# A change to a kernel

A Trainium2 kernel in Tile for eight cores. Each change is traced through the code before it is run; then its result is given, and at the end why.

## The inputs

From the reference program:

~~~python
D_MODEL = 1024
BATCH = 1
SEQ = 512
DEPTH = 1
HEAD_DIM = 128
DSA_HEADS = 4
MOBA_HEADS = 4
IDX_HEADS = 8
IDX_DIM = 64
DSA_TOPK_MAX = 256
MOBA_BLOCK = 256
MOBA_TOPK = 3
D_FF = -(-8 * D_MODEL // 768) * 256
ROPE_THETA = 10000.0
EPS = 1e-6
NEG = -1e30
DSA_Q_BLOCK = 128
MOBA_Q_BLOCK = 32
DSA_W = DSA_HEADS * HEAD_DIM
MOBA_W = MOBA_HEADS * HEAD_DIM
IN_SIZES = (DSA_W, DSA_W, DSA_W, IDX_HEADS * IDX_DIM, IDX_DIM, IDX_HEADS,
            MOBA_W, MOBA_W, MOBA_W, D_MODEL, D_MODEL)
IN_W = sum(IN_SIZES)
N_MOD = 6
kernel_name = "hybrid_dsa_moba_gated_block"
_drawn_inputs = setup_float32
def setup_float32(seed: int = 0) -> dict:
    key = jax.random.key(0)
    ks = jax.random.split(key, 16)
    f32 = jnp.float32
    def w(k, shape, fan_in):
        return jax.random.normal(k, shape, f32) * fan_in ** -0.5
    def gain(k, shape):
        return 1.0 + 0.02 * jax.random.normal(k, shape, f32)
    return {
        "x": jax.random.normal(ks[0], (BATCH, SEQ, D_MODEL), f32),
        "c": jax.random.normal(ks[1], (BATCH, D_MODEL), f32),
        "w_mod": w(ks[2], (DEPTH, D_MODEL, N_MOD * D_MODEL), D_MODEL),
        "b_mod": 0.02 * jax.random.normal(ks[3], (DEPTH, N_MOD * D_MODEL), f32),
        "g_mix_norm": gain(ks[4], (DEPTH, D_MODEL)),
        "g_ffn_norm": gain(ks[5], (DEPTH, D_MODEL)),
        "w_in": w(ks[6], (DEPTH, D_MODEL, IN_W), D_MODEL),
        "g_q_dsa": gain(ks[7], (DEPTH, HEAD_DIM)),
        "g_k_dsa": gain(ks[8], (DEPTH, HEAD_DIM)),
        "g_q_moba": gain(ks[9], (DEPTH, HEAD_DIM)),
        "g_k_moba": gain(ks[10], (DEPTH, HEAD_DIM)),
        "w_br_dsa": w(ks[11], (DEPTH, DSA_W, D_MODEL), DSA_W),
        "w_br_moba": w(ks[12], (DEPTH, MOBA_W, D_MODEL), MOBA_W),
        "w_out": w(ks[13], (DEPTH, D_MODEL, D_MODEL), D_MODEL),
        "w_gate_up": w(ks[14], (DEPTH, D_MODEL, 2 * D_FF), D_MODEL),
        "w_down": w(ks[15], (DEPTH, D_FF, D_MODEL), D_FF),
    }
def setup_float32(seed=0):
    import zlib
    import numpy as np
    out = dict(_drawn_inputs(seed))
    spreads = {}
    factors = {'g_mix_norm': 7.535,
     'g_ffn_norm': 4.032,
     'g_q_dsa': 8.0,
     'g_k_dsa': 8.0,
     'g_q_moba': 8.0,
     'g_k_moba': 8.0}
    for name, (base, spread) in spreads.items():
        noise = np.random.default_rng([zlib.crc32(name.encode()), seed]).standard_normal(out[name].shape)
        drawn = base * np.exp(spread * noise) if base else spread * noise
        out[name] = __import__('jax').numpy.asarray(drawn.astype(out[name].dtype))
    for name, factor in factors.items():
        out[name] = (out[name] * factor).astype(out[name].dtype)
    return out
def setup_inputs():
    return {k: jnp.asarray(v).astype(jnp.bfloat16) for k, v in setup_float32(0).items()}
~~~

## The kernel

This version passes the check below.

~~~python
import numpy as np
import ml_dtypes
import concourse.bass as bass
from concourse import mybir
BF = mybir.dt.bfloat16
F32 = mybir.dt.float32
ALU = mybir.AluOpType
AF = mybir.ActivationFunctionType
AX = mybir.AxisListType
RG = [list(range(8))]
NEG = -1e30
EPS = 1e-6
S, D = 512, 1024
def input_shard_spec():
    return {}
def _rope(dim):
    inv = np.float32(10000.0) ** (-np.arange(0, dim, 2, dtype=np.float32) / np.float32(dim))
    ang = np.arange(S, dtype=np.float32)[:, None] * inv[None, :].astype(np.float32)
    return np.cos(ang).astype(np.float32), np.sin(ang).astype(np.float32)
def _consts():
    ch, sh = _rope(128)
    ci, si = _rope(64)
    rope = np.stack([ch.reshape(4, 128, 64), sh.reshape(4, 128, 64)]).transpose(2, 1, 0, 3).astype(np.float32)
    ir = np.zeros((8, 128, 2, 64), np.float32)
    cm = np.zeros((8, 128, 256), np.float32)
    sel = np.zeros((8, 128, 4, 128), np.float32)
    fl = np.zeros((8, 128, 8), np.float32)
    f2 = np.zeros((8, 2, 128), np.float32)
    for r in range(8):
        rows = slice(64 * r, 64 * r + 64)
        for g in range(2):
            ir[r, 64 * g:64 * g + 64, 0] = np.concatenate([ci[rows], ci[rows]], 1)
            ir[r, 64 * g:64 * g + 64, 1] = np.concatenate([-si[rows], si[rows]], 1)
        for half in range(2):
            for i in range(64):
                q = 64 * r + i
                key = half * 256 + np.arange(256)
                cm[r, half * 64 + i] = np.where(key <= q, np.float32(-1e-30) * key, NEG)
        if r < 4:
            for half in range(2):
                for par in range(2):
                    for i in range(64):
                        sel[r, half * 64 + i, half * 2 + par, par * 64 + i] = 1.0
        f2[r, 0 if r < 4 else 1] = 1.0
        fl[r, :, r] = 1.0
    tri = np.where(np.arange(128)[None, :] <= np.arange(128)[:, None], 0.0, NEG)
    bf = ml_dtypes.bfloat16
    matb = np.stack([np.eye(128), tri], axis=1).astype(bf)
    return rope, ir, matb, cm, sel.astype(bf), fl, f2.astype(bf)
def kernel(tc, ins, outs):
    nc = tc.nc
    with tc.sbuf_pool(name="sb", bufs=1) as sb, tc.psum_pool(name="ps", bufs=1) as pp:
        _body(tc, nc, ins, outs[0], sb, pp)
def _body(tc, nc, ins, out, sb, pp):
    V, A, G, T, SY = nc.vector, nc.scalar, nc.gpsimd, nc.tensor, nc.sync
    rope_c, ir_c, matb_c, cm_c, sel_c, fl_c, f2_c = _consts()
    rope_d = nc.inline_tensor(rope_c, name="rope_tab")
    ir_d = nc.inline_tensor(ir_c, name="ir_tab")
    matb_d = nc.inline_tensor(matb_c, name="matb_tab")
    cm_d = nc.inline_tensor(cm_c, name="cm_tab")
    sel_d = nc.inline_tensor(sel_c, name="sel_tab")
    fl_d = nc.inline_tensor(fl_c, name="fl_tab")
    f2_d = nc.inline_tensor(f2_c, name="f2_tab")
    pid = nc.partition_id()
    TAGS = {"wgu": "widx", "wd": "wqkv", "m1": "hf", "m2": "rope", "x1a": "cg", "x1": "sg"}
    def st(shape, dt, name):
        return sb.tile(list(shape), dt, name=name, tag=TAGS.get(name, name))
    def rot(shape, dt, name, bufs):
        return sb.tile(list(shape), dt, name=name, tag=name, bufs=bufs)
    NB = {"q": 4, "l": 2, "c": 2}
    def ps(tag, dt=F32, n=512, name="ps"):
        return pp.tile([128, n], dt, name=name, tag=tag, bufs=NB[tag])
    w_in = ins["w_in"][0].rearrange("(k p) n -> p k n", p=128)
    w_mod = ins["w_mod"][0].rearrange("(k p) n -> p k n", p=128)
    w_gu = ins["w_gate_up"][0].rearrange("(k p) n -> p k n", p=128)
    mod1f = st([128, 8, 2], F32, "mod1f")
    mod2f = st([128, 8, 4], F32, "mod2f")
    Hh = st([128, 8, 8, 64], BF, "Hh")
    Hl = st([128, 8, 8, 64], BF, "Hl")
    kk = st([128, 8, 2, 64], BF, "kk")
    gr = st([128, 2, 8, 64], BF, "gr")
    ma = st([128, 8, 256], BF, "ma")
    orr = st([128, 8, 64], BF, "orr")
    H2 = st([128, 8, 8, 64], BF, "H2")
    X1 = st([128, 8, 64], F32, "X1")
    ar2 = st([128, 8, S], BF, "ar2")
    AR = [t[:].rearrange("p a b c -> p a (b c)") for t in (Hh, Hl)] + [ar2[:]]
    OUT = H2[:].rearrange("p a b c -> p (a b c)").rearrange("p (j r c) -> p j r c", j=4, r=8)
    recv = [mod1f, mod2f, Hh, Hl, kk, gr, ma, orr, H2, X1, ar2]
    small = st([24, 128], BF, "small")
    for i, nm in enumerate(("c", "g_mix_norm", "g_ffn_norm")):
        SY.dma_start(out=small[8 * i:8 * i + 8, :], in_=ins[nm][0].rearrange("(k p) -> k p", p=128))
    matb = st([128, 2, 128], BF, "matb")
    SY.dma_start(out=matb[:], in_=matb_d[:, :, :])
    xo = st([64, D], BF, "xo")
    A.dma_start(out=xo[:], in_=ins["x"][0][bass.ds(pid * 64, 64), :])
    gqk = st([2, 256], BF, "gqk")
    for i, nm in enumerate(("g_q_dsa", "g_q_moba", "g_k_dsa", "g_k_moba")):
        A.dma_start(out=gqk[i % 2:i % 2 + 1, 128 * (i // 2):128 * (i // 2) + 128], in_=ins[nm][:, :])
    f2 = st([2, 128], BF, "f2")
    A.dma_start(out=f2[:], in_=f2_d[bass.ds(pid, 1), :, :].rearrange("a p s -> p (a s)"))
    wm1 = st([128, 8, 256], BF, "wm1")
    SY.dma_start(out=wm1[:], in_=w_mod[:, :, bass.ds(pid * 256, 256)])
    bm = st([1, 768], BF, "bm")
    SY.dma_start(out=bm[:, 0:256], in_=ins["b_mod"][:, bass.ds(pid * 256, 256)])
    SY.dma_start(out=bm[:, 256:768], in_=ins["b_mod"][:, bass.ds(pid * 512 + 2048, 512)])
    ir = st([128, 2, 64], F32, "ir")
    SY.dma_start(out=ir[:], in_=ir_d[bass.ds(pid, 1), :, :, :].rearrange("a p s c -> p (a s) c"))
    widx = st([128, 8, 584], BF, "widx")
    SY.dma_start(out=widx[:], in_=w_in[:, :, 1536:2120])
    rope = st([128, 4, 2, 64], F32, "rope")
    SY.dma_start(out=rope[:], in_=rope_d[:, :, :, :])
    cm = st([128, 256], F32, "cm")
    SY.dma_start(out=cm[:], in_=cm_d[bass.ds(pid, 1), :, :].rearrange("a p s -> p (a s)"))
    hoff = pid * 128 + (pid // 4) * 1608
    wqkv = st([128, 8, 3, 128], BF, "wqkv")
    for i in range(3):
        SY.dma_start(out=wqkv[:, :, i, :], in_=w_in[:, :, bass.ds(hoff + 512 * i, 128)])
    sel = st([128, 4, 128], BF, "sel")
    SY.dma_start(out=sel[:], in_=sel_d[bass.ds(pid, 1), :, :, :].rearrange("a p s c -> p (a s) c"))
    fl = st([128, 8], F32, "fl")
    SY.dma_start(out=fl[:], in_=fl_d[bass.ds(pid, 1), :, :].rearrange("a p s -> p (a s)"))
    wg = st([128, 2, 8, 128], BF, "wg")
    wm2 = st([128, 8, 512], BF, "wm2")
    wbr = st([128, 8, D], BF, "wbr")
    wo = st([128, 8, D], BF, "wo")
    def gate(tiles, src):
        for t in tiles:
            A.copy(t, src)
    def load_mid():
        for i in range(2):
            SY.dma_start(out=wg[:, i, :, :], in_=w_in[:, :, bass.ds(pid * 128 + (3656 + 1024 * i), 128)])
        for i in range(2):
            SY.dma_start(out=wm2[:, 4 * i:4 * i + 4, :], in_=w_mod[:, 4 * i:4 * i + 4, bass.ds(pid * 512 + 2048, 512)])
        for i, nm in enumerate(("w_br_dsa", "w_br_moba")):
            v = ins[nm][0].rearrange("(k p) n -> p k n", p=128)
            for j in range(2):
                SY.dma_start(out=wbr[:, 4 * i + 2 * j:4 * i + 2 * j + 2, :], in_=v[:, 2 * j:2 * j + 2, :])
        v = ins["w_out"][0].rearrange("(k p) n -> p k n", p=128)
        for i in range(4):
            SY.dma_start(out=wo[:, 2 * i:2 * i + 2, :], in_=v[:, 2 * i:2 * i + 2, :])
    def load_late(wgu, wd):
        for i in range(2):
            SY.dma_start(out=wgu[:, i, :, :], in_=w_gu[:, :, bass.ds(pid * 352 + 2816 * i, 352)])
        wdv = ins["w_down"][0].rearrange("(r q) n -> q r n", q=352)
        for m in range(3):
            n = 128 if m < 2 else 96
            SY.dma_start(out=wd[0:n, m, :, :], in_=wdv[m * 128:m * 128 + n, :, bass.ds(pid * 128, 128)])
    I32 = mybir.dt.int32
    def rsqrt(dst, src, eps, tmp, iters=3):
        xe, t = tmp
        V.tensor_scalar(xe, src, eps, None, ALU.add)
        V.tensor_scalar(dst.bitcast(I32), xe.bitcast(I32), -0.5, float(0x5f3759df), ALU.mult, ALU.add)
        for _ in range(iters):
            V.tensor_tensor(t, dst, dst, ALU.mult)
            V.scalar_tensor_tensor(t, t, -0.5, xe, ALU.mult, ALU.mult)
            V.scalar_tensor_tensor(dst, t, 1.5, dst, ALU.add, ALU.mult)
    ident = matb[:, 0, :]
    oneb = st([128, 128], BF, "oneb")
    V.memset(oneb[:], 1.0)
    col = tc.collective(replica_groups=RG, shared_outs=[t[:] for t in recv], sems=14)
    with col as cc:
        sems = iter(cc.sems)
        def gather(dst, src, repeat=None, rearrange=None):
            s = next(sems)
            kw = dict(repeat=repeat) if repeat else dict(rearrange=rearrange)
            cc.remote_dma_broadcast_einops(dst, src, remote_sem=s, **kw)
            cc.wait_inc(s, 16, acquire=[dst])
        ss = st([64, 2], F32, "ss")
        scr = st([64, 512], BF, "scr")
        scr2 = st([64, 512], BF, "scr2")
        A.activation(scr[:], xo[:, 0:512], AF.Square, accum_out=ss[:, 0:1])
        V.scalar_tensor_tensor(scr2[:], xo[:, 512:1024], 1.0, xo[:, 512:1024], ALU.mult, ALU.mult, accum_out=ss[:, 1:2])
        ssum = st([64, 1], F32, "ssum")
        V.tensor_tensor(ssum[:], ss[:, 0:1], ss[:, 1:2], ALU.add)
        rstd = st([64, 1], F32, "rstd")
        rt = st([64, 2], F32, "rt")
        rsqrt(rstd[:], ssum[:], D * EPS, (rt[:, 0:1], rt[:, 1:2]))
        dgf = st([64, 64], F32, "dgf")
        dgh = st([64, 64], BF, "dgh")
        dgl = st([64, 64], BF, "dgl")
        V.tensor_scalar(dgf[:], ident[0:64, 0:64], rstd[:], float(D) ** 0.5, ALU.mult, ALU.mult)
        V.tensor_copy(dgh[:], dgf[:])
        V.tensor_tensor(dgl[:], dgf[:], dgh[:], ALU.subtract)
        px = ps("l", name="px")
        for k in range(8):
            T.matmul(px[:, 64 * k:64 * k + 64], xo[:, 128 * k:128 * k + 128], dgh[:], start=True, stop=False)
            T.matmul(px[:, 64 * k:64 * k + 64], xo[:, 128 * k:128 * k + 128], dgl[:], start=False, stop=True)
        pt = ps("c", BF, 32, "pt")
        T.transpose(pt[:, 0:24], small[:], ident[0:24, 0:24])
        sm = st([128, 24], F32, "sm")
        V.tensor_copy(sm[:], pt[:, 0:24])
        th = st([128, 8], F32, "th")
        A.activation(th[:], sm[:, 0:8], AF.Tanh, scale=0.5)
        V.tensor_scalar(th[:], th[:], 0.5, 0.5, ALU.mult, ALU.add)
        silu = st([128, 8], F32, "silu")
        V.tensor_tensor(silu[:], th[:], sm[:, 0:8], ALU.mult)
        shl = st([128, 8, 2], BF, "shl")
        V.tensor_copy(shl[:, :, 0], silu[:])
        V.tensor_tensor(shl[:, :, 1], silu[:], shl[:, :, 0], ALU.subtract)
        one0 = st([1, 2], BF, "one0")
        V.memset(one0[:, 0:1], 1.0)
        V.memset(one0[:, 1:2], 0.0)
        def modpart(w, nb, b0, full, name):
            pm = ps("c", F32, 2 * nb, "pm")
            for j in range(nb):
                for k in range(8):
                    T.matmul(pm[:, 2 * j:2 * j + 2], w[:, k, 128 * j:128 * j + 128], shl[:, k, :],
                             start=k == 0, stop=False)
                T.matmul(pm[:, 2 * j:2 * j + 2], bm[0:1, b0 + 128 * j:b0 + 128 * j + 128], one0[:],
                         start=False, stop=True)
            mine = st([128, nb], F32, name)
            V.reduce_sum(mine[:], pm[:].rearrange("p (j two) -> p j two", two=2), axis=AX.X)
            gather(full[:], mine[:], repeat="R p f -> S p R f")
            return full[:].rearrange("p r j -> p (r j)")
        mod1 = modpart(wm1, 2, 0, mod1f, "mod1m")
        am = st([128, 8], F32, "am")
        V.scalar_tensor_tensor(am[:], mod1[:, 8:16], 1.0, sm[:, 8:16], ALU.add, ALU.mult)
        hf = st([128, 8, 64], F32, "hf")
        hh = st([128, 8, 64], BF, "hh")
        hl = st([128, 8, 64], BF, "hl")
        for q in range(2):
            sl = slice(4 * q, 4 * q + 4)
            for k in range(4 * q, 4 * q + 4):
                V.tensor_scalar(hf[:, k, :], px[:, 64 * k:64 * k + 64], am[:, k:k + 1], mod1[:, k:k + 1], ALU.mult, ALU.add)
            A.copy(hh[:, sl, :], hf[:, sl, :])
        for q in range(2):
            sl = slice(4 * q, 4 * q + 4)
            V.tensor_tensor(hl[:, sl, :], hf[:, sl, :], hh[:, sl, :], ALU.subtract)
        gather(Hh[:], hh[:], repeat="R p c f -> S p R c f")
        pk = ps("c", F32, 72, "pk")
        for c, src in ((0, hh), (1, hl)):
            for k in range(8):
                for g in range(2):
                    T.matmul(pk[64 * g:64 * g + 64, :], src[:, k, :], widx[:, k, 512:584],
                             start=(c == 0 and k == 0), stop=(c == 1 and k == 7))
        pq = ps("l", F32, 256, "pq")
        for c, src in ((0, hh), (1, hl)):
            for k in range(8):
                for g in range(2):
                    T.matmul(pq[64 * g:64 * g + 64, :], src[:, k, :], widx[:, k, 256 * g:256 * g + 256],
                             start=(c == 0 and k == 0), stop=(c == 1 and k == 7))
        ka = st([64, 64], F32, "ka")
        kb = st([64, 64], F32, "kb")
        khl = st([64, 4, 64], BF, "khl")
        V.memset(khl[:, 3, :], 0.0)
        V.tensor_tensor(ka[:], pk[0:64, 0:64], ir[0:64, 0, :], ALU.mult)
        V.tensor_tensor(kb[:].rearrange("p (a f) -> p a f", a=2), pk[0:64, 0:64].rearrange("p (a f) -> p a f", a=2)[:, ::-1, :],
                        ir[0:64, 1, :].rearrange("p (a f) -> p a f", a=2), ALU.mult)
        V.tensor_tensor(ka[:], ka[:], kb[:], ALU.add)
        V.tensor_copy(khl[:, 0:2, :], ka[:].unsqueeze(1).to_broadcast([64, 2, 64]))
        V.tensor_tensor(khl[:, 2, :], ka[:], khl[:, 0, :], ALU.subtract)
        ptk = ps("c", BF, 128, "ptk")
        for i in range(2):
            T.transpose(ptk[:, 64 * i:64 * i + 64], khl[:, 2 * i:2 * i + 2, :].rearrange("p a f -> p (a f)"), ident[0:64, 0:64])
        kt = st([128, 2, 64], BF, "kt")
        V.tensor_copy(kt[:].rearrange("p a f -> p (a f)"), ptk[:])
        gather(kk[:], kt[:], repeat="R p c f -> S p R c f")
        gather(Hl[:], hl[:], repeat="R p c f -> S p R c f")
        wabs = st([128, 8], F32, "wabs")
        wsgn = st([128, 8], F32, "wsgn")
        A.activation(wabs[:], pk[:, 64:72], AF.Abs, scale=(8 ** -0.5) * (64 ** -0.5))
        A.activation(wsgn[:], pk[:, 64:72], AF.Sign)
        qa = st([128, 4, 64], F32, "qa")
        qb = st([128, 4, 64], F32, "qb")
        pq3 = pq[:].rearrange("p (h f) -> p h f", h=4)
        V.tensor_tensor(qa[:], pq3, ir[:, 0, :].unsqueeze(1).to_broadcast([128, 4, 64]), ALU.mult)
        for a in range(2):
            V.tensor_tensor(qb[:, :, 32 * a:32 * a + 32], pq3[:, :, 32 - 32 * a:64 - 32 * a],
                            ir[:, 1, 32 * a:32 * a + 32].unsqueeze(1).to_broadcast([128, 4, 32]), ALU.mult)
        V.tensor_tensor(qa[:], qa[:], qb[:], ALU.add)
        qhl = st([128, 4, 2, 64], BF, "qhl")
        A.copy(qhl[:, :, 0, :], qa[:])
        V.tensor_tensor(qhl[:, :, 1, :], qa[:], qhl[:, :, 0, :], ALU.subtract)
        ptq = ps("c", BF, 512, "ptq")
        for h in range(4):
            T.transpose(ptq[:, 128 * h:128 * h + 128], qhl[:, h, :, :].rearrange("p a f -> p (a f)"), ident)
        qT = st([128, 4, 128], BF, "qT")
        V.tensor_copy(qT[:, 0:2, :].rearrange("p a f -> p (a f)"), ptq[:, 0:256])
        A.copy(qT[:, 2:4, :].rearrange("p a f -> p (a f)"), ptq[:, 256:512])
        score = st([128, 256], F32, "score")
        prev = cm
        for hp in range(4):
            pl = ps("l", name="pl")
            for e in range(2):
                h = hp + 4 * e
                for c in range(2):
                    for half in range(2):
                        T.matmul(pl[64 * half:64 * half + 64, 256 * e:256 * e + 256], qT[:, hp, 64 * e:64 * e + 64],
                                 kk[:, 4 * half:4 * half + 4, c, :], start=c == 0, stop=c == 1)
            for e in range(2):
                h = hp + 4 * e
                rl = rot([128, 256], F32, "rl", 3)
                A.activation(rl[:], pl[:, 256 * e:256 * e + 256], AF.Relu, scale=wabs[:, h:h + 1])
                V.scalar_tensor_tensor(score[:], rl[:], wsgn[:, h:h + 1], prev[:], ALU.mult, ALU.add)
                prev = score
        so = st([128, 128], F32, "so")
        wk = st([128, 256], F32, "wk")
        src = score
        for r in range(16):
            V.max(so[:, 8 * r:8 * r + 8], src[:])
            if r < 15:
                V.match_replace(wk[:], so[:, 8 * r:8 * r + 8], src[:], -3e38)
            src = wk
        mg = st([64, 128], F32, "mg")
        V.tensor_tensor(mg[:], so[0:64, :], so[64:128, 127::-1], ALU.max)
        thr = st([128, 1], F32, "thr")
        V.tensor_reduce(thr[0:64, :], mg[:], axis=AX.X, op=ALU.min)
        V.tensor_copy(thr[64:128, :], thr[0:64, :])
        mk = st([128, 256], BF, "mk")
        V.tensor_scalar(mk[:], score[:], thr[:], NEG, ALU.is_lt, ALU.mult)
        pgb = ps("c", F32, 256, "pgb")
        T.matmul(pgb[:], f2[:], gqk[:], start=True, stop=True)
        gb = st([128, 2, 128], F32, "gb")
        A.copy(gb[:].rearrange("p a f -> p (a f)"), pgb[:])
        ng = st([128, 2, 64], F32, "ng")
        A.mul(ng[:], gb[:, :, 64:128], -1.0)
        cg = st([128, 4, 2, 128], F32, "cg")
        sg = st([128, 4, 2, 128], F32, "sg")
        for hf_ in range(2):
            o = slice(64 * hf_, 64 * hf_ + 64)
            gs_ = ng[:] if hf_ == 0 else gb[:, :, 0:64]
            for i in range(2):
                G.tensor_tensor(cg[:, :, i, o], rope[:, :, 0, :], gb[:, i, o].unsqueeze(1).to_broadcast([128, 4, 64]), ALU.mult)
                G.tensor_tensor(sg[:, :, i, o], rope[:, :, 1, :], gs_[:, i, :].unsqueeze(1).to_broadcast([128, 4, 64]), ALU.mult)
        gate([wg[0:1, 0, 0, 0:1]], Hl[0:1, 7, 0, 0:1])
        load_mid()
        pz = [ps("q", F32, 384, "pz") for _ in range(4)]
        for j in range(4):
            for k in range(8):
                for e in range(2):
                    T.matmul(pz[j][64 * e:64 * e + 64, 256:384], Hh[:, 2 * j + e, k, :], wqkv[:, k, 2, :], start=k == 0, stop=k == 7)
            for k in range(8):
                for e in range(2):
                    T.matmul(pz[j][64 * e:64 * e + 64, 0:256], Hh[:, 2 * j + e, k, :], wqkv[:, k, 0:2, :], start=k == 0, stop=False)
        vv = st([128, 4, 128], BF, "vv")
        sq = st([128, 4, 2], F32, "sq")
        pw = st([128, 4, 2], F32, "pw")
        qkT = st([128, 4, 4, 128], BF, "qkT")
        nscq = st([128, 4], F32, "nscq")
        for j in range(4):
            for k in range(8):
                for e in range(2):
                    T.matmul(pz[j][64 * e:64 * e + 64, 0:256], Hl[:, 2 * j + e, k, :], wqkv[:, k, 0:2, :], start=False, stop=k == 7)
            A.copy(vv[:, j, :], pz[j][:, 256:384])
            for i in range(2):
                sc_ = rot([128, 128], BF, "sc_", 2)
                A.activation(sc_[:], pz[j][:, 128 * i:128 * i + 128], AF.Square, accum_out=sq[:, j, i:i + 1])
            pt_ = rot([128, 4], F32, "pt_", 4)
            rsqrt(pw[:, j, :], sq[:, j, :], 128 * EPS, (pt_[:, 0:2], pt_[:, 2:4]))
            V.tensor_scalar(pw[:, j, 1:2], pw[:, j, 1:2], 128 ** 0.5, None, ALU.mult)
            xq = rot([128, 256], F32, "xq", 3)
            A.copy(xq[:, 0:128], pz[j][:, 0:128])
            A.activation(xq[:, 128:256], pz[j][:, 128:256], AF.Copy, scale=pw[:, j, 1:2])
            ta = rot([128, 256], F32, "ta", 3)
            tb = rot([128, 256], F32, "tb", 3)
            G.tensor_tensor(ta[:], xq[:], cg[:, j].rearrange("p a f -> p (a f)"), ALU.mult)
            x4 = xq[:].rearrange("p (i a f) -> p i a f", i=2, a=2)
            G.tensor_tensor(tb[:].rearrange("p (i a f) -> p i a f", i=2, a=2), x4[:, :, ::-1, :],
                            sg[:, j].rearrange("p i (a f) -> p i a f", a=2), ALU.mult)
            G.tensor_tensor(ta[:], ta[:], tb[:], ALU.add)
            qkh = rot([128, 2, 256], BF, "qkh", 2)
            A.copy(qkh[:, 0, :], ta[:])
            G.tensor_tensor(qkh[:, 1, :], ta[:], qkh[:, 0, :], ALU.subtract)
            ptz = ps("c", BF, 512, "ptz")
            for c in range(2):
                for i in range(2):
                    T.transpose(ptz[:, 256 * i + 128 * c:256 * i + 128 * c + 128], qkh[:, c, 128 * i:128 * i + 128], ident)
            A.copy(qkT[:, j].rearrange("p a f -> p (a f)"), ptz[:])
            V.tensor_scalar(nscq[:, j:j + 1], pw[:, j, 0:1], -1.0, None, ALU.mult)
        gs = st([128, 2, S], BF, "gs")
        for i in range(2):
            p = ps("l", name="pg_")
            for k in range(8):
                T.matmul(p[:].rearrange("p (r f) -> p r f", r=8), wg[:, i, k, :], Hh[:, :, k, :], start=k == 0, stop=k == 7)
            tg = rot([128, S], F32, "tg", 2)
            A.activation(tg[:], p[:], AF.Tanh, scale=0.5)
            G.tensor_scalar(gs[:, i, :], tg[:], 0.5, 0.5, ALU.mult, ALU.add)
        gather(gr[:], gs[:], rearrange="R p h (S f) -> S p h R f")
        mod2 = modpart(wm2, 4, 256, mod2f, "mod2m")
        pS = []
        for j in range(4):
            L = 128 * (j + 1)
            p = ps("q", name="pS")
            p3 = p[:, 0:L].rearrange("p (t f) -> p t f", f=128)
            T.matmul(p3, qkT[:, j, 0, :], qkT[:, 0:j + 1, 2, :], start=True, stop=False)
            T.matmul(p3, qkT[:, j, 0, :], qkT[:, 0:j + 1, 3, :], start=False, stop=False)
            T.matmul(p3, qkT[:, j, 1, :], qkT[:, 0:j + 1, 2, :], start=False, stop=False)
            T.matmul(p[:, 128 * j:L], ident, matb[:, 1, :], start=False, stop=j == 0)
            pS.append(p)
        pxo = ps("c", BF, 512, "pxo")
        for k in range(8):
            T.transpose(pxo[:, 64 * k:64 * k + 64], xo[:, 128 * k:128 * k + 128], ident[0:64, 0:64])
        xoT = st([128, 8, 64], F32, "xoT")
        A.copy(xoT[:], pxo[:].rearrange("p (k f) -> p k f", k=8))
        af = st([128, 8], F32, "af")
        V.scalar_tensor_tensor(af[:], mod2[:, 16:24], 1.0, sm[:, 16:24], ALU.add, ALU.mult)
        afr = st([128, 8], F32, "afr")
        V.tensor_scalar(afr[:], af[:], float(D) ** 0.5, None, ALU.mult)
        sf = st([128, 8, 2], BF, "sf")
        V.tensor_copy(sf[:, :, 0], mod2[:, 8:16])
        V.tensor_tensor(sf[:, :, 1], mod2[:, 8:16], sf[:, :, 0], ALU.subtract)
        gtf = st([128, 1], F32, "gtf")
        gt8 = st([128, 8], F32, "gt8")
        V.tensor_tensor(gt8[:], mod2[:, 24:32], fl[:], ALU.mult)
        V.reduce_sum(gtf[:], gt8[:], axis=AX.X)
        gather(ma[:], mk[:], repeat="R p f -> S p R f")
        wgu = st([128, 2, 8, 352], BF, "wgu")
        wd = st([128, 3, 8, 128], BF, "wd")
        gate([wgu[0:1, 0, 0, 0:1]], ma[0:1, 7, 0:1])
        load_late(wgu, wd)
        oT = st([128, S], BF, "oT")
        for j in range(4):
            L = 128 * (j + 1)
            p = pS[j]
            if j >= 1:
                mms = []
                for half in range(2 if j >= 2 else 1):
                    n = min(256, L - 256 * half)
                    for par in range(2):
                        mms.append((half, par, n))
                for a, (half, par, n) in enumerate(mms):
                    T.matmul(p[:, 256 * half:256 * half + n], sel[:, 2 * half + par, :], ma[:, 2 * j + par, 0:n],
                             start=False, stop=a == len(mms) - 1)
            mx = rot([128, 1], F32, "mx", 4)
            V.reduce_max(mx[:], p[:, 0:L], axis=AX.X)
            nb = rot([128, 1], F32, "nb", 4)
            V.tensor_tensor(nb[:], mx[:], nscq[:, j:j + 1], ALU.mult)
            pe = rot([128, S], BF, "pe", 4)
            smx = rot([128, 1], F32, "smx", 4)
            A.activation(pe[:, 0:L], p[:, 0:L], AF.Exp, scale=pw[:, j, 0:1], bias=nb[:], accum_out=smx[:])
            ri = rot([128, 1], F32, "ri", 4)
            V.reciprocal(ri[:], smx[:])
            V.tensor_scalar(pe[:, 0:L], pe[:, 0:L], ri[:], None, ALU.mult)
            ptp = ps("l", BF, 512, "ptp")
            for t in range(j + 1):
                T.transpose(ptp[:, 128 * t:128 * t + 128], pe[:, 128 * t:128 * t + 128], ident)
            pts = rot([128, S], BF, "pts", 4)
            V.tensor_copy(pts[:, 0:L], ptp[:, 0:L])
            po = ps("c", F32, 128, "po")
            for t in range(j + 1):
                T.matmul(po[:], vv[:, t, :], pts[:, 128 * t:128 * t + 128], start=t == 0, stop=t == j)
            A.copy(oT[:, 128 * j:128 * j + 128], po[:])
        gather(orr[:], oT[:], rearrange="R p (S f) -> S p R f")
        biasf = ps("c", F32, 12, "biasf")
        bff = st([128, 6], F32, "bff")
        hbf = st([128, 6], F32, "hbf")
        V.memset(bff[:], 0.0)
        for m in range(3):
            n = 128 if m < 2 else 96
            for g in range(2):
                c = 2 * (2 * m + g)
                for k in range(8):
                    T.matmul(biasf[0:n, c:c + 2], wgu[:, g, k, 128 * m:128 * m + n], sf[:, k, :], start=k == 0, stop=k == 7)
        b3 = biasf[:].rearrange("p (j two) -> p j two", two=2)
        V.reduce_sum(bff[:, 0:4], b3[:, 0:4, :], axis=AX.X)
        V.reduce_sum(bff[0:96, 4:6], b3[0:96, 4:6, :], axis=AX.X)
        V.tensor_scalar(hbf[:], bff[:], 0.5, None, ALU.mult)
        mgd = st([128, 8, 64], BF, "mgd")
        pA = ps("q", name="pA")
        pB = ps("q", name="pB")
        for br, p in ((0, pA), (1, pB)):
            for ct in range(8):
                for h in range(4):
                    T.matmul(p[:, 64 * ct:64 * ct + 64], wbr[:, 4 * br + h, 128 * ct:128 * ct + 128],
                             orr[:, 4 * br + h, :], start=h == 0, stop=h == 3)
        m1 = st([128, S], F32, "m1")
        m2 = st([128, S], F32, "m2")
        V.tensor_tensor(m1[:], pA[:], gr[:, 0].rearrange("p r f -> p (r f)"), ALU.mult)
        V.tensor_tensor(m2[:], pB[:], gr[:, 1].rearrange("p r f -> p (r f)"), ALU.mult)
        V.tensor_tensor(mgd[:].rearrange("p r f -> p (r f)"), m1[:], m2[:], ALU.add)
        pX = ps("q", name="pX")
        for ct in range(8):
            for k in range(8):
                T.matmul(pX[:, 64 * ct:64 * ct + 64], wo[:, k, 128 * ct:128 * ct + 128], mgd[:, k, :],
                         start=k == 0, stop=k == 7)
        x1 = st([128, 8, 64], F32, "x1")
        V.tensor_tensor(x1[:], pX[:].rearrange("p (k f) -> p k f", k=8),
                        mod2[:, 0:8].unsqueeze(2).to_broadcast([128, 8, 64]), ALU.mult)
        V.tensor_tensor(x1[:], x1[:], xoT[:], ALU.add)
        x1s = st([128, 8, 64], BF, "x1s")
        A.activation(x1s[:], x1[:], AF.Square)
        x1a = st([128, 8, 64], F32, "x1a")
        V.tensor_tensor(x1a[:], x1[:], afr[:].unsqueeze(2).to_broadcast([128, 8, 64]), ALU.mult)
        pn = ps("l", F32, 64, "pn")
        for k in range(8):
            T.matmul(pn[:], oneb[:], x1s[:, k, :], start=k == 0, stop=k == 7)
        r2 = st([128, 64], F32, "r2")
        rr = st([128, 2, 64], F32, "rr")
        rsqrt(r2[:], pn[:], D * EPS, (rr[:, 0, :], rr[:, 1, :]))
        h2 = st([128, 8, 64], BF, "h2")
        V.tensor_tensor(h2[:], x1a[:], r2[:].unsqueeze(1).to_broadcast([128, 8, 64]), ALU.mult)
        gather(H2[:], h2[:], repeat="R p c f -> S p R c f")
        for m in range(3):
            n = 128 if m < 2 else 96
            pg = []
            for g in range(2):
                p = ps("q", name="pg")
                for k in range(8):
                    T.matmul(p[0:n, :].rearrange("p (r f) -> p r f", r=8), wgu[:, g, k, 128 * m:128 * m + n], H2[:, :, k, :],
                             start=k == 0, stop=k == 7)
                pg.append(p)
            tt = rot([128, S], F32, "tt", 2)
            gg = rot([128, S], F32, "gg", 2)
            A.activation(tt[0:n, :], pg[0][0:n, :], AF.Tanh, scale=0.5, bias=hbf[0:n, 2 * m:2 * m + 1])
            A.activation(gg[0:n, :], pg[0][0:n, :], AF.Identity, scale=0.5, bias=hbf[0:n, 2 * m:2 * m + 1])
            V.scalar_tensor_tensor(gg[0:n, :], tt[0:n, :], 1.0, gg[0:n, :], ALU.add, ALU.mult)
            ac = st([128, S], BF, f"ac{m}")
            V.scalar_tensor_tensor(ac[0:n, :], pg[1][0:n, :], bff[0:n, 2 * m + 1:2 * m + 2], gg[0:n, :], ALU.add, ALU.mult)
            gather(AR[m][0:n], ac[0:n], repeat="R p f -> S p R f")
            if m == 0:
                gather(X1[:], x1[:], rearrange="R p S f -> S p R f")
        py = ps("l", name="py")
        for m in range(3):
            n = 128 if m < 2 else 96
            for r in range(8):
                T.matmul(py[:], wd[0:n, m, r, :], AR[m][0:n, r, :], start=(m == 0 and r == 0), stop=(m == 2 and r == 7))
        yo = st([128, S], BF, "yo")
        V.scalar_tensor_tensor(yo[:], py[:], gtf[:], X1[:].rearrange("p r f -> p (r f)"), ALU.mult, ALU.add)
        pyt = ps("c", BF, 512, "pyt")
        for j in range(4):
            T.transpose(pyt[:, 128 * j:128 * j + 128], yo[:, 128 * j:128 * j + 128], ident)
        yt = st([128, 4, 128], BF, "yt")
        V.tensor_copy(yt[:].rearrange("p j c -> p (j c)"), pyt[:])
        gather(OUT, yt[:], repeat="R p j c -> S p j R c")
    SY.dma_start(out=out[0].rearrange("(j p) d -> p j d", p=128), in_=OUT.rearrange("p j r c -> p j (r c)"))
~~~

## The check

Each version is built for the chip and then run in the instruction-level simulator with its race detector on. The run must end, and the outputs must be finite and agree with the reference within bounds. A version can fail by a data race, a semaphore race, a deadlock, NaN or inf, wrong values, a read of memory that it has not written, or a refusal by the build. The simulator fills memory that was never written with NaN and refuses most reads of bytes that still belong to an earlier tile. Tile gives a tile its slot at its first write; tiles of one tag take their slots in the order in which the code first writes them, while other ready work may be reordered; a deadlock over slots is found when the kernel is built. The race detector takes semaphore waits and drains, with what follows from them, as order. Queue order serves between TensorE's matmuls and transposes, except in the row-tile case below; on another engine it does not order a compute instruction's write after an earlier compute instruction's read, whatever the distance. It also counts as data races, when nothing orders them, two engines on one PSUM bank and 32-partition quadrant, reads included; two matmuls from different row tiles of one tiling mode into one bank and quadrant; and two Pool instructions in which different Q7 cores both read or both write the same 16 partitions, the cores being counted from each operand's start partition. A wait on an engine's compute instruction covers its earlier compute instructions. Most reads of SBUF or PSUM bytes last written under another tensor's name are refused, padding included.

## Change 1, to the kernel above

~~~diff
--- before.py
+++ after.py
@@ -88,60 +88,79 @@
     OUT = H2[:].rearrange("p a b c -> p (a b c)").rearrange("p (j r c) -> p j r c", j=4, r=8)
     recv = [mod1f, mod2f, Hh, Hl, kk, gr, ma, orr, H2, X1, ar2]
     small = st([24, 128], BF, "small")
-    for i, nm in enumerate(("c", "g_mix_norm", "g_ffn_norm")):
-        SY.dma_start(out=small[8 * i:8 * i + 8, :], in_=ins[nm][0].rearrange("(k p) -> k p", p=128))
-    matb = st([128, 2, 128], BF, "matb")
-    SY.dma_start(out=matb[:], in_=matb_d[:, :, :])
+    def ld_small(eng, i, nm):
+        eng.dma_start(out=small[8 * i:8 * i + 8, :], in_=ins[nm][0].rearrange("(k p) -> k p", p=128))
+    ld_small(SY, 0, "c")
+    wm1 = st([128, 8, 256], BF, "wm1")
+    SY.dma_start(out=wm1[:], in_=w_mod[:, :, bass.ds(pid * 256, 256)])
     xo = st([64, D], BF, "xo")
     A.dma_start(out=xo[:], in_=ins["x"][0][bass.ds(pid * 64, 64), :])
+    ld_small(A, 1, "g_mix_norm")
+    ld_small(A, 2, "g_ffn_norm")
+    bm = st([1, 768], BF, "bm")
+    A.dma_start(out=bm[:, 0:256], in_=ins["b_mod"][:, bass.ds(pid * 256, 256)])
+    ir = st([128, 2, 64], F32, "ir")
+    widx = st([128, 8, 584], BF, "widx")
+    SY.dma_start(out=widx[:, 0:4, :], in_=w_in[:, 0:4, 1536:2120])
+    SY.dma_start(out=ir[:], in_=ir_d[bass.ds(pid, 1), :, :, :].rearrange("a p s c -> p (a s) c"))
     gqk = st([2, 256], BF, "gqk")
     for i, nm in enumerate(("g_q_dsa", "g_q_moba", "g_k_dsa", "g_k_moba")):
         A.dma_start(out=gqk[i % 2:i % 2 + 1, 128 * (i // 2):128 * (i // 2) + 128], in_=ins[nm][:, :])
     f2 = st([2, 128], BF, "f2")
     A.dma_start(out=f2[:], in_=f2_d[bass.ds(pid, 1), :, :].rearrange("a p s -> p (a s)"))
-    wm1 = st([128, 8, 256], BF, "wm1")
-    SY.dma_start(out=wm1[:], in_=w_mod[:, :, bass.ds(pid * 256, 256)])
-    bm = st([1, 768], BF, "bm")
-    SY.dma_start(out=bm[:, 0:256], in_=ins["b_mod"][:, bass.ds(pid * 256, 256)])
-    SY.dma_start(out=bm[:, 256:768], in_=ins["b_mod"][:, bass.ds(pid * 512 + 2048, 512)])
-    ir = st([128, 2, 64], F32, "ir")
-    SY.dma_start(out=ir[:], in_=ir_d[bass.ds(pid, 1), :, :, :].rearrange("a p s c -> p (a s) c"))
-    widx = st([128, 8, 584], BF, "widx")
-    SY.dma_start(out=widx[:], in_=w_in[:, :, 1536:2120])
+    A.dma_start(out=bm[:, 256:768], in_=ins["b_mod"][:, bass.ds(pid * 512 + 2048, 512)])
+    def gate(dst, src):
+        A.activation(dst, src, AF.Copy, scale=0.0)
+    cm = st([128, 256], F32, "cm")
     rope = st([128, 4, 2, 64], F32, "rope")
-    SY.dma_start(out=rope[:], in_=rope_d[:, :, :, :])
-    cm = st([128, 256], F32, "cm")
+    matb = st([128, 2, 128], BF, "matb")
+    fl = st([128, 8], F32, "fl")
+    sel = st([128, 4, 128], BF, "sel")
+    gate(widx[0:1, 4, 0:1], wm1[0:1, 0, 0:1])
+    SY.dma_start(out=widx[:, 4:8, :], in_=w_in[:, 4:8, 1536:2120])
+    gate(cm[0:1, 0:1], wm1[0:1, 0, 0:1])
     SY.dma_start(out=cm[:], in_=cm_d[bass.ds(pid, 1), :, :].rearrange("a p s -> p (a s)"))
     hoff = pid * 128 + (pid // 4) * 1608
     wqkv = st([128, 8, 3, 128], BF, "wqkv")
-    for i in range(3):
-        SY.dma_start(out=wqkv[:, :, i, :], in_=w_in[:, :, bass.ds(hoff + 512 * i, 128)])
-    sel = st([128, 4, 128], BF, "sel")
-    SY.dma_start(out=sel[:], in_=sel_d[bass.ds(pid, 1), :, :, :].rearrange("a p s c -> p (a s) c"))
-    fl = st([128, 8], F32, "fl")
-    SY.dma_start(out=fl[:], in_=fl_d[bass.ds(pid, 1), :, :].rearrange("a p s -> p (a s)"))
     wg = st([128, 2, 8, 128], BF, "wg")
     wm2 = st([128, 8, 512], BF, "wm2")
     wbr = st([128, 8, D], BF, "wbr")
     wo = st([128, 8, D], BF, "wo")
-    def gate(tiles, src):
-        for t in tiles:
-            A.copy(t, src)
-    def load_mid():
+    def load_qkv(src):
+        gate(wqkv[0:1, 0, :, 0], src)
+        gate(rope[0:1, 0, 0, 0:1], src[:, 0:1])
+        SY.dma_start(out=rope[:], in_=rope_d[:, :, :, :])
+        for i in range(3):
+            SY.dma_start(out=wqkv[:, :, i, :], in_=w_in[:, :, bass.ds(hoff + 512 * i, 128)])
+    def load_mid(src):
+        gate(wg[0:1, :, 0, 0], src)
         for i in range(2):
             SY.dma_start(out=wg[:, i, :, :], in_=w_in[:, :, bass.ds(pid * 128 + (3656 + 1024 * i), 128)])
+        gate(wm2[0:1, 0::4, 0], src)
         for i in range(2):
             SY.dma_start(out=wm2[:, 4 * i:4 * i + 4, :], in_=w_mod[:, 4 * i:4 * i + 4, bass.ds(pid * 512 + 2048, 512)])
+        gate(sel[0:1, 0, 0:1], src[:, 0:1])
+        SY.dma_start(out=sel[:], in_=sel_d[bass.ds(pid, 1), :, :, :].rearrange("a p s c -> p (a s) c"))
+        gate(matb[0:1, 0, 0:1], src[:, 0:1])
+        SY.dma_start(out=matb[:], in_=matb_d[:, :, :])
+        gate(fl[0:1, 0:1], src[:, 0:1])
+        SY.dma_start(out=fl[:], in_=fl_d[bass.ds(pid, 1), :, :].rearrange("a p s -> p (a s)"))
+    def load_br(src):
+        gate(wbr[0:1, 0::2, 0], src)
         for i, nm in enumerate(("w_br_dsa", "w_br_moba")):
             v = ins[nm][0].rearrange("(k p) n -> p k n", p=128)
             for j in range(2):
                 SY.dma_start(out=wbr[:, 4 * i + 2 * j:4 * i + 2 * j + 2, :], in_=v[:, 2 * j:2 * j + 2, :])
+    def load_wo(src):
+        gate(wo[0:1, 0::2, 0], src)
         v = ins["w_out"][0].rearrange("(k p) n -> p k n", p=128)
         for i in range(4):
             SY.dma_start(out=wo[:, 2 * i:2 * i + 2, :], in_=v[:, 2 * i:2 * i + 2, :])
-    def load_late(wgu, wd):
+    def load_late(wgu, wd, src):
+        gate(wgu[0:1, :, 0, 0], src[:, 0:2])
         for i in range(2):
             SY.dma_start(out=wgu[:, i, :, :], in_=w_gu[:, :, bass.ds(pid * 352 + 2816 * i, 352)])
+        gate(wd[0:1, :, 0, 0], src[:, 0:3])
         wdv = ins["w_down"][0].rearrange("(r q) n -> q r n", q=352)
         for m in range(3):
             n = 128 if m < 2 else 96
@@ -155,9 +174,11 @@
             V.tensor_tensor(t, dst, dst, ALU.mult)
             V.scalar_tensor_tensor(t, t, -0.5, xe, ALU.mult, ALU.mult)
             V.scalar_tensor_tensor(dst, t, 1.5, dst, ALU.add, ALU.mult)
-    ident = matb[:, 0, :]
     oneb = st([128, 128], BF, "oneb")
     V.memset(oneb[:], 1.0)
+    idt = st([128, 128], BF, "idt")
+    G.affine_select(idt[:], oneb[:], pattern=[[-1, 128]], compare_op=ALU.is_equal, fill=0.0, base=0, channel_multiplier=1)
+    ident = idt[:]
     col = tc.collective(replica_groups=RG, shared_outs=[t[:] for t in recv], sems=14)
     with col as cc:
         sems = iter(cc.sems)
@@ -166,26 +187,6 @@
             kw = dict(repeat=repeat) if repeat else dict(rearrange=rearrange)
             cc.remote_dma_broadcast_einops(dst, src, remote_sem=s, **kw)
             cc.wait_inc(s, 16, acquire=[dst])
-        ss = st([64, 2], F32, "ss")
-        scr = st([64, 512], BF, "scr")
-        scr2 = st([64, 512], BF, "scr2")
-        A.activation(scr[:], xo[:, 0:512], AF.Square, accum_out=ss[:, 0:1])
-        V.scalar_tensor_tensor(scr2[:], xo[:, 512:1024], 1.0, xo[:, 512:1024], ALU.mult, ALU.mult, accum_out=ss[:, 1:2])
-        ssum = st([64, 1], F32, "ssum")
-        V.tensor_tensor(ssum[:], ss[:, 0:1], ss[:, 1:2], ALU.add)
-        rstd = st([64, 1], F32, "rstd")
-        rt = st([64, 2], F32, "rt")
-        rsqrt(rstd[:], ssum[:], D * EPS, (rt[:, 0:1], rt[:, 1:2]))
-        dgf = st([64, 64], F32, "dgf")
-        dgh = st([64, 64], BF, "dgh")
-        dgl = st([64, 64], BF, "dgl")
-        V.tensor_scalar(dgf[:], ident[0:64, 0:64], rstd[:], float(D) ** 0.5, ALU.mult, ALU.mult)
-        V.tensor_copy(dgh[:], dgf[:])
-        V.tensor_tensor(dgl[:], dgf[:], dgh[:], ALU.subtract)
-        px = ps("l", name="px")
-        for k in range(8):
-            T.matmul(px[:, 64 * k:64 * k + 64], xo[:, 128 * k:128 * k + 128], dgh[:], start=True, stop=False)
-            T.matmul(px[:, 64 * k:64 * k + 64], xo[:, 128 * k:128 * k + 128], dgl[:], start=False, stop=True)
         pt = ps("c", BF, 32, "pt")
         T.transpose(pt[:, 0:24], small[:], ident[0:24, 0:24])
         sm = st([128, 24], F32, "sm")
@@ -213,17 +214,40 @@
             V.reduce_sum(mine[:], pm[:].rearrange("p (j two) -> p j two", two=2), axis=AX.X)
             gather(full[:], mine[:], repeat="R p f -> S p R f")
             return full[:].rearrange("p r j -> p (r j)")
+        ss = st([64, 2], F32, "ss")
+        scr = st([64, 512], BF, "scr")
+        scr2 = st([64, 512], BF, "scr2")
+        A.activation(scr[:], xo[:, 0:512], AF.Square, accum_out=ss[:, 0:1])
+        V.scalar_tensor_tensor(scr2[:], xo[:, 512:1024], 1.0, xo[:, 512:1024], ALU.mult, ALU.mult, accum_out=ss[:, 1:2])
+        ssum = st([64, 1], F32, "ssum")
+        V.tensor_tensor(ssum[:], ss[:, 0:1], ss[:, 1:2], ALU.add)
+        rstd = st([64, 1], F32, "rstd")
+        rt = st([64, 2], F32, "rt")
+        rsqrt(rstd[:], ssum[:], D * EPS, (rt[:, 0:1], rt[:, 1:2]))
+        dgf = st([64, 64], F32, "dgf")
+        dgh = st([64, 64], BF, "dgh")
+        dgl = st([64, 64], BF, "dgl")
+        V.tensor_scalar(dgf[:], ident[0:64, 0:64], rstd[:], float(D) ** 0.5, ALU.mult, ALU.mult)
+        V.tensor_copy(dgh[:], dgf[:])
+        V.tensor_tensor(dgl[:], dgf[:], dgh[:], ALU.subtract)
+        px = ps("l", name="px")
+        for k in range(8):
+            T.matmul(px[:, 64 * k:64 * k + 64], xo[:, 128 * k:128 * k + 128], dgh[:], start=True, stop=False)
+            T.matmul(px[:, 64 * k:64 * k + 64], xo[:, 128 * k:128 * k + 128], dgl[:], start=False, stop=True)
+        xs = st([128, 512], F32, "xs")
+        A.copy(xs[:], px[:])
         mod1 = modpart(wm1, 2, 0, mod1f, "mod1m")
         am = st([128, 8], F32, "am")
         V.scalar_tensor_tensor(am[:], mod1[:, 8:16], 1.0, sm[:, 8:16], ALU.add, ALU.mult)
         hf = st([128, 8, 64], F32, "hf")
         hh = st([128, 8, 64], BF, "hh")
         hl = st([128, 8, 64], BF, "hl")
-        for q in range(2):
-            sl = slice(4 * q, 4 * q + 4)
-            for k in range(4 * q, 4 * q + 4):
-                V.tensor_scalar(hf[:, k, :], px[:, 64 * k:64 * k + 64], am[:, k:k + 1], mod1[:, k:k + 1], ALU.mult, ALU.add)
-            A.copy(hh[:, sl, :], hf[:, sl, :])
+        for k in (0, 1, 2, 3, 4):
+            V.tensor_scalar(hf[:, k, :], xs[:, 64 * k:64 * k + 64], am[:, k:k + 1], mod1[:, k:k + 1], ALU.mult, ALU.add)
+        for k in (5, 6, 7):
+            A.activation(hf[:, k, :], xs[:, 64 * k:64 * k + 64], AF.Identity, scale=am[:, k:k + 1], bias=mod1[:, k:k + 1])
+        V.tensor_copy(hh[:, 0:4, :], hf[:, 0:4, :])
+        A.copy(hh[:, 4:8, :], hf[:, 4:8, :])
         for q in range(2):
             sl = slice(4 * q, 4 * q + 4)
             V.tensor_tensor(hl[:, sl, :], hf[:, sl, :], hh[:, sl, :], ALU.subtract)
@@ -256,6 +280,9 @@
         kt = st([128, 2, 64], BF, "kt")
         V.tensor_copy(kt[:].rearrange("p a f -> p (a f)"), ptk[:])
         gather(kk[:], kt[:], repeat="R p c f -> S p R c f")
+        load_qkv(kt[0:1, 0, 0:3])
+        load_mid(kk[0:1, 7, 0, 0:2])
+        load_br(Hl[0:1, 7, 7, 0:4])
         gather(Hl[:], hl[:], repeat="R p c f -> S p R c f")
         wabs = st([128, 8], F32, "wabs")
         wsgn = st([128, 8], F32, "wsgn")
@@ -323,31 +350,27 @@
             for i in range(2):
                 G.tensor_tensor(cg[:, :, i, o], rope[:, :, 0, :], gb[:, i, o].unsqueeze(1).to_broadcast([128, 4, 64]), ALU.mult)
                 G.tensor_tensor(sg[:, :, i, o], rope[:, :, 1, :], gs_[:, i, :].unsqueeze(1).to_broadcast([128, 4, 64]), ALU.mult)
-        gate([wg[0:1, 0, 0, 0:1]], Hl[0:1, 7, 0, 0:1])
-        load_mid()
         pz = [ps("q", F32, 384, "pz") for _ in range(4)]
-        for j in range(4):
-            for k in range(8):
-                for e in range(2):
-                    T.matmul(pz[j][64 * e:64 * e + 64, 256:384], Hh[:, 2 * j + e, k, :], wqkv[:, k, 2, :], start=k == 0, stop=k == 7)
-            for k in range(8):
-                for e in range(2):
-                    T.matmul(pz[j][64 * e:64 * e + 64, 0:256], Hh[:, 2 * j + e, k, :], wqkv[:, k, 0:2, :], start=k == 0, stop=False)
         vv = st([128, 4, 128], BF, "vv")
         sq = st([128, 4, 2], F32, "sq")
         pw = st([128, 4, 2], F32, "pw")
         qkT = st([128, 4, 4, 128], BF, "qkT")
         nscq = st([128, 4], F32, "nscq")
         for j in range(4):
+            for c, H in ((0, Hh), (1, Hl)):
+                for k in range(8):
+                    for e in range(2):
+                        T.matmul(pz[j][64 * e:64 * e + 64, 0:256], H[:, 2 * j + e, k, :], wqkv[:, k, 0:2, :],
+                                 start=(c == 0 and k == 0), stop=(c == 1 and k == 7))
             for k in range(8):
                 for e in range(2):
-                    T.matmul(pz[j][64 * e:64 * e + 64, 0:256], Hl[:, 2 * j + e, k, :], wqkv[:, k, 0:2, :], start=False, stop=k == 7)
+                    T.matmul(pz[j][64 * e:64 * e + 64, 256:384], Hh[:, 2 * j + e, k, :], wqkv[:, k, 2, :], start=k == 0, stop=k == 7)
             A.copy(vv[:, j, :], pz[j][:, 256:384])
             for i in range(2):
                 sc_ = rot([128, 128], BF, "sc_", 2)
                 A.activation(sc_[:], pz[j][:, 128 * i:128 * i + 128], AF.Square, accum_out=sq[:, j, i:i + 1])
             pt_ = rot([128, 4], F32, "pt_", 4)
-            rsqrt(pw[:, j, :], sq[:, j, :], 128 * EPS, (pt_[:, 0:2], pt_[:, 2:4]))
+            rsqrt(pw[:, j, :], sq[:, j, :], 128 * EPS, (pt_[:, 0:2], pt_[:, 2:4]), 2)
             V.tensor_scalar(pw[:, j, 1:2], pw[:, j, 1:2], 128 ** 0.5, None, ALU.mult)
             xq = rot([128, 256], F32, "xq", 3)
             A.copy(xq[:, 0:128], pz[j][:, 0:128])
@@ -405,10 +428,7 @@
         V.tensor_tensor(gt8[:], mod2[:, 24:32], fl[:], ALU.mult)
         V.reduce_sum(gtf[:], gt8[:], axis=AX.X)
         gather(ma[:], mk[:], repeat="R p f -> S p R f")
-        wgu = st([128, 2, 8, 352], BF, "wgu")
-        wd = st([128, 3, 8, 128], BF, "wd")
-        gate([wgu[0:1, 0, 0, 0:1]], ma[0:1, 7, 0:1])
-        load_late(wgu, wd)
+        load_wo(mk[0:1, 0:4])
         oT = st([128, S], BF, "oT")
         for j in range(4):
             L = 128 * (j + 1)
@@ -442,6 +462,9 @@
                 T.matmul(po[:], vv[:, t, :], pts[:, 128 * t:128 * t + 128], start=t == 0, stop=t == j)
             A.copy(oT[:, 128 * j:128 * j + 128], po[:])
         gather(orr[:], oT[:], rearrange="R p (S f) -> S p R f")
+        wgu = st([128, 2, 8, 352], BF, "wgu")
+        wd = st([128, 3, 8, 128], BF, "wd")
+        load_late(wgu, wd, oT[0:1, 448:452])
         biasf = ps("c", F32, 12, "biasf")
         bff = st([128, 6], F32, "bff")
         hbf = st([128, 6], F32, "hbf")
@@ -487,7 +510,7 @@
             T.matmul(pn[:], oneb[:], x1s[:, k, :], start=k == 0, stop=k == 7)
         r2 = st([128, 64], F32, "r2")
         rr = st([128, 2, 64], F32, "rr")
-        rsqrt(r2[:], pn[:], D * EPS, (rr[:, 0, :], rr[:, 1, :]))
+        rsqrt(r2[:], pn[:], D * EPS, (rr[:, 0, :], rr[:, 1, :]), 2)
         h2 = st([128, 8, 64], BF, "h2")
         V.tensor_tensor(h2[:], x1a[:], r2[:].unsqueeze(1).to_broadcast([128, 8, 64]), ALU.mult)
         gather(H2[:], h2[:], repeat="R p c f -> S p R c f")
~~~

### Trace

1. The hunks, in order.
 - Prologue: `small` is loaded by three calls on SY and A. `wm1`, `bm`, `ir`, `widx` are reordered, with `widx` split at k=4. `gate` becomes an ACT Copy with `scale=0.0`. `rope`, `matb`, `fl`, `sel`, `wqkv` move into `load_qkv` and `load_mid`; `load_br`, `load_wo` and `load_late` take a source.
 - `ident` now comes from `idt`, made by `G.affine_select`.
 - The norm block moves below `modpart`; `xs` copies `px`.
 - `hf` is split between V (k 0 to 4) and A (k 5 to 7).
 - Three loader calls are placed between `gather(kk...)` and `gather(Hl...)`.
 - `pz` matmuls are reordered, and two rsqrts use 2 iterations.
 - `load_wo` follows `gather(ma)`; `load_late` follows `gather(orr)`.

2. Identity: `pattern=[[-1, 128]]`, `channel_multiplier=1`, base 0 gives p - j. Partition 0 keeps column 0, partition 63 keeps column 63, partition 127 keeps column 127; every other entry is 0. The input `oneb` is set by `V.memset` just above, and both operands are SBUF, legal for Pool. `ident[0:24, 0:24]` is therefore a valid identity for `small`. The only remaining use of `matb` is `matb[:, 1, :]`, the triangle. This closes.

3. Early gates: `gate(widx[0:1, 4, 0:1], wm1[0:1, 0, 0:1])` reads `wm1`, written by the SY load above it. The element lies inside the following DMA to `widx[:, 4:8, :]`, so it is overwritten. The `cm` gate has the same shape, [1,1] to [1,1], and the full `cm` DMA follows it. All three parts of `bm` and `small` are written before `pt` and `modpart`. Closed by these writes.

4. `load_qkv(kt[0:1, 0, 0:3])`: destination `wqkv[0:1, 0, :, 0]` has 3 elements, the source 3. `kt` was written by `V.tensor_copy` two lines earlier. Then `rope` gets a [1,1] gate and its whole load; `cg` and `sg` read it later in the code. Each of the three `wqkv` loads covers its gated element. Clean.

5. `load_mid(kk[0:1, 7, 0, 0:2])`: `wg[0:1, :, 0, 0]` is 2 elements; `wm2[0:1, 0::4, 0]` picks k = 0 and 4, also 2. `sel`, `matb` and `fl` take one each. The source `kk` was just acquired by `gather(kk[:], kt[:], ...)`, whose `cc.wait_inc(s, 16, acquire=[dst])` stands before this call. So the gated bytes exist under the name `kk` at that point.

6. `load_br(Hl[0:1, 7, 7, 0:4])`: `wbr[0:1, 0::2, 0]` picks k = 0, 2, 4, 6, four elements against four, so shapes agree. Question: who writes `Hl` before this read? The printed writes of `Hl` are sought in order. `recv` lists it; the prologue writes nothing to it; `gather(Hh[:], hh[:], ...)` writes `Hh`; `gather(kk...)` writes `kk`. The sole writer is `gather(Hl[:], hl[:], repeat="R p c f -> S p R c f")`, on the line after `load_br`. The wait for its arrivals is inside that later call.

7. Following that read through. In the earlier version the gate on `Hl[0:1, 7, 0, 0:1]` stood after the gather, so it took its dependence from the arrival of the gather. Now the ACT instruction is traced first, and the dependency analysis sees a read and then a write: the gather is a write after this read, not its source. On each core the local gather that names `Hl` as destination can thus be held behind its own gate read. Slot 7 of `Hl` is filled by rank 7, whose own send comes after its own gate. `Hl` has its own tag, so no earlier tile initialised those bytes. At the read, `Hl[0:1, 7, 7, 0:4]` holds never-written fill, NaN in the simulator.

8. Does `scale=0.0` excuse it? The Copy still reads its input, and 0 times NaN is NaN. The values in `wbr` are overwritten by the DMAs that follow, so no bad number would reach an output; the fault is the read itself, which the check forbids. Were a remote rank to run ahead and land its bytes first, the read would still be unordered against that remote write, since no wait on the Hl semaphore precedes it. That second shape is a data race, dependent on skew; with the cores running alike and the sends following their gates, the unwritten read comes first.

9. Norm and `hf`: `xs` is written from `px` by A in whole, 512 columns; V handles k = 0, 4 and A handles 5, 7, with `am` and `mod1` as [128,1] operands. `hh[:, 4:8, :]` reads `hf` from both engines, a dependency that Tile tracks. Iterations: the seed is off by about 3.4 percent at most, and two steps bring it to about 5e-6, far within bf16. Both close.

10. `pz`: for j = 0, c = 0, k = 0 starts columns 0:256 and c = 1, k = 7 ends them; only then does `start=k == 0` touch columns 256:384. The Trainium skill's PSUM page says a starting matmul clears the bits of the whole bank in its quadrants, not the data. The q/k group is already complete, so nothing more is added to it. The same holds for j = 3, in its own bank. Closed.

11. Late loads: `load_wo(mk[0:1, 0:4])` has 4 against 4 and `mk` is written long before. `load_late` uses `oT[0:1, 448:452]`, written by j = 3; `wgu` takes the slot of `widx`, whose matmul reads are finished in code order, and `wd` that of `wqkv`. Growth is `xs` 2 KiB and `idt` 256 bytes, small against roughly 200 KB of 208 KiB.

12. Weighing: everything else closes, while step 7 leaves a gate reading `Hl` ahead of its only writer. A possible race on the same bytes ranks below it, as it needs rank skew. The forecast is a refusal for a read of memory never written.

Verdict before the run: it reads memory that it has not written, or goes out of bounds (chance of passing: 6 in 100).

### Result

The version read memory that it had not written, or went out of bounds.

~~~text
concourse.bass_interp.WorkerFailure: Worker process crashed during simulation: 2 (exit code 1), 3 (exit code 1), 4 (exit code 1), 5 (exit code 1), 6 (exit code 1), 7 (exit code 1), 8 (exit code 1)
Worker 2 raised RuntimeError: Attempt to read data for sbuf tensor Hl_110 (id: 9) accessed memory that's uninitialized
(The other workers' errors are in this exception's `raised`, and on stderr.)
~~~

## Trying a fix

Step 7 found this fault: worker 2's message names `Hl_110` (id 9), the tensor that `load_br(Hl[0:1, 7, 7, 0:4])` reads. A repair can place that call after `gather(Hl[:], hl[:], ...)`, which keeps the intended arrival gate. The other gate sources are written or acquired first.

~~~diff
--- before.py
+++ after.py
@@ -283,6 +283,6 @@
         load_qkv(kt[0:1, 0, 0:3])
         load_mid(kk[0:1, 7, 0, 0:2])
+        gather(Hl[:], hl[:], repeat="R p c f -> S p R c f")
         load_br(Hl[0:1, 7, 7, 0:4])
-        gather(Hl[:], hl[:], repeat="R p c f -> S p R c f")
         wabs = st([128, 8], F32, "wabs")
         wsgn = st([128, 8], F32, "wsgn")
~~~

The gate now follows the acquire of `Hl`, so its read waits for the count of 16. The `Hl` sends need only `hl`, which no loader gate feeds, so no cycle between cores is expected. No tile, semaphore or space is added. The remaining risk is a later fault that the crash hid, such as in the reordered `pz` groups or the late slot reuse by `wgu` and `wd`; both trace clean. Chance of passing: 88 in 100.

The patched version passed the check.

The pass confirms that moving `load_br` below `gather(Hl...)` cures the read; the version was not run on a chip. Only the order of two lines changed, so the `wbr` loads keep the gate on `Hl` that the change gave them, and no part of the change is given up. It orders no more than that gate asks. The `pz` reorder and the `wgu` and `wd` reuse passed with the whole, but no run tested them alone.

## Why change 1 failed

The rule that decides the case is that `cc.wait_inc(s, 16, acquire=[dst])` holds no engine and, of this core's reads and writes of `dst`, binds only the later ones. A read traced before that call gets no wait. Before the change, the one gate that read `Hl` stood after the gather, so it was a later read.

On a chip, by the code, the Copy could read stale bytes, and the loads that follow overwrite the gated elements of `wbr`. The read would leave no wrong number, but it is unordered against the peers' pushes.

The trace in hindsight. The forecast before the run was right, and steps 6 and 7 decided it: the sole writer of `Hl` is "on the line after `load_br`".

Step 3 miscounts in "All three parts of `bm` and `small`": `small` has three loads, but `bm` has two, columns 0:256 and 256:768.

Step 9 is false in "V handles k = 0, 4": the loop is `for k in (0, 1, 2, 3, 4)`, five slices, with `(5, 6, 7)` on A.

Step 7's account of the local gather held behind its own gate rests on builder behaviour not printed. The result does not need it.

Step 8's possible race is the same misplaced read seen under skew; the patched order puts the wait before it. The pass agrees with the conclusions of the other closed steps, though it tests none of them alone.

To carry over. When an instruction reads a buffer filled by peers, a gate that only takes its source there included, check that the gather's `wait_inc` with that buffer in `acquire=` stands earlier in the code than the read, since it binds later accesses alone.
